# A change to a kernel

A Trainium2 kernel in raw Bass. Each change is traced through the code before it is run; then its result is given, and at the end why.

## The inputs

From the reference program:

~~~python
D_MODEL = 1024
BATCH = 1
SEQ = 1024
DEPTH = 1
DEC_BATCH = 8
DEC_SEQ = 4
PAST_LEN = 4096
PAGE_SIZE = 128
HEAD_DIM = 64
A_HEADS = 4
A_QK = 2 * HEAD_DIM
A_VDIM = 2 * HEAD_DIM
A_WIDTH = A_HEADS * A_VDIM
B_HEADS = 8
B_WIDTH = B_HEADS * HEAD_DIM
MIX_WIDTH = A_WIDTH + B_WIDTH
DILATIONS = ((128, 1), (512, 4), (2048, 16))
B_WINDOW = 2048
COL_SPLITS = (A_HEADS * A_QK, A_HEADS * A_QK, A_WIDTH, B_WIDTH, B_WIDTH, B_WIDTH)
IN_COLS = 2 * A_HEADS * A_QK + A_WIDTH + 3 * B_WIDTH
Q_BLOCK = 128
PEER_HEADS = 8
N_KEYS = 128
N_EXPERTS = N_KEYS * N_KEYS
PEER_TOPK = 16
D_KEY = 128
PEER_BLOCK = 128
RMS_EPS = 1e-6
NEG_INF = -1e30
kernel_name = 'hymba_diffattn_dilated_peer_step'
_drawn_inputs = setup_inputs
def setup_inputs(seed: int = 0) -> dict:
    key = jax.random.key(seed)
    ks = jax.random.split(key, 24)
    f32 = jnp.float32
    n_pages = PAST_LEN // PAGE_SIZE
    n_used = DEC_BATCH * n_pages
    n_phys = n_used + max(1, n_used // 4)
    buf = min(B_WINDOW, PAST_LEN)
    def nrm(k, shape, scale):
        return jax.random.normal(k, shape, f32) * scale
    def gain(k, n):
        return 1.0 + nrm(k, (DEPTH, n), 0.05)
    page_table = jax.random.permutation(ks[4], n_phys)[:n_used].reshape(DEC_BATCH, n_pages).astype(jnp.int32)
    return {
        'x_prompt': nrm(ks[0], (BATCH, SEQ, D_MODEL), 1.0),
        'x_sample': nrm(ks[1], (DEC_BATCH, DEC_SEQ, D_MODEL), 1.0),
        'cache_a_k': nrm(ks[2], (DEPTH, n_phys, PAGE_SIZE, A_HEADS, A_QK), 1.0),
        'cache_a_v': nrm(ks[3], (DEPTH, n_phys, PAGE_SIZE, A_HEADS, A_VDIM), 1.0),
        'page_table': page_table,
        'state_b_k': nrm(ks[5], (DEPTH, DEC_BATCH, buf, B_HEADS, HEAD_DIM), 1.0),
        'state_b_v': nrm(ks[6], (DEPTH, DEC_BATCH, buf, B_HEADS, HEAD_DIM), 1.0),
        'norm1_g': gain(ks[7], D_MODEL),
        'w_in': nrm(ks[8], (DEPTH, D_MODEL, IN_COLS), D_MODEL ** -0.5),
        'qnorm_a': gain(ks[9], HEAD_DIM),
        'knorm_a': gain(ks[10], HEAD_DIM),
        'lambda_q1': nrm(ks[11], (DEPTH, HEAD_DIM), 0.1),
        'lambda_k1': nrm(ks[12], (DEPTH, HEAD_DIM), 0.1),
        'lambda_q2': nrm(ks[13], (DEPTH, HEAD_DIM), 0.1),
        'lambda_k2': nrm(ks[14], (DEPTH, HEAD_DIM), 0.1),
        'subln_g': gain(ks[15], A_VDIM),
        'qnorm_b': gain(ks[16], HEAD_DIM),
        'knorm_b': gain(ks[17], HEAD_DIM),
        'w_out': nrm(ks[18], (DEPTH, MIX_WIDTH, D_MODEL), MIX_WIDTH ** -0.5),
        'norm2_g': gain(ks[19], D_MODEL),
        'peer_wq': nrm(ks[20], (DEPTH, D_MODEL, PEER_HEADS * D_KEY), D_MODEL ** -0.5),
        'peer_subkeys': nrm(ks[21], (DEPTH, PEER_HEADS, 2, N_KEYS, D_KEY // 2), (D_KEY // 2) ** -0.5),
        'peer_u': nrm(ks[22], (DEPTH, N_EXPERTS, D_MODEL), D_MODEL ** -0.5),
        'peer_v': nrm(ks[23], (DEPTH, N_EXPERTS, D_MODEL), 0.25),
    }
def setup_inputs(seed=0):
    import zlib
    import numpy as np
    out = dict(_drawn_inputs(seed))
    spreads = {}
    factors = {'qnorm_b': 4.096}
    for name, (base, spread) in spreads.items():
        noise = np.random.default_rng([zlib.crc32(name.encode()), seed]).standard_normal(out[name].shape)
        drawn = base * np.exp(spread * noise) if base else spread * noise
        out[name] = __import__('jax').numpy.asarray(drawn.astype(out[name].dtype))
    for name, factor in factors.items():
        out[name] = (out[name] * factor).astype(out[name].dtype)
    return out
~~~

## The kernel

This version passes the check below. Parts that the changes do not touch are left out, as marked.

~~~python
from contextlib import ExitStack
import numpy as np
import concourse.bass as bass
from concourse import mybir
F32 = mybir.dt.float32
F32R = mybir.dt.float32r
BF16 = mybir.dt.bfloat16
I32 = mybir.dt.int32
U32 = mybir.dt.uint32
ALU = mybir.AluOpType
ACT = mybir.ActivationFunctionType
AX_X = mybir.AxisListType.X
P = 128
D = 1024
KD = D // P
SEQ = 1024
DB, DQ = 8, 4
NS = DB * DQ
NT = SEQ + NS
TILES = -(-NT // P)
TP = TILES * P
COLS = 3072
SEG = 512
NSEG = COLS // SEG
HD = 64
EPS = 1e-6
NEG = -1e30
# ... lines 28 to 33 stand in the diff
    if not isinstance(value, int) or value > 0:
        eng.wait_ge(sem, value)
def turns(eng, n, body):
    body(0)
    if n > 1:
        with eng.Fori(1, n) as i:
            body(i)
# ... lines 41 to 59 left out
def project(nc, io, sems, ident, bank):
    with ExitStack() as ctx:
        def sb(name, shape, dt=F32):
            return ctx.enter_context(nc.sbuf_tensor(name, shape, dt))
        KH = KD // 2
        w_raw = sb("w_raw", [P, 2, KH, SEG])
        w = [[sb(f"w_{part}{r}", [P, 2, KH, SEG], F32R) for part in ("hi", "lo")] for r in range(2)]
        xn = sb("xn_T", [P, KD, TP])
        x = [[sb(f"x_{part}{r}", [P, KD, P], F32R) for part in ("hi", "lo")] for r in range(3)]
# ... lines 69 to 74 left out
        qkT = [sb(f"qk_T{r}", [P, 4, P]) for r in range(3)]
# ... lines 76 to 87 left out
        x_loaded = [sems(f"x_loaded{r}") for r in range(2)]
# ... lines 89 to 91 left out
        x_hi, x_lo = sems("x_hi_ready"), sems("x_lo_ready")
# ... lines 93 to 99 left out
        QK, K, V = (0, 1, 3, 4), (1, 4), (2, 5)
# ... lines 101 to 113 left out
        def tiles(eng, c, body, between=lambda half: None):
# ... lines 115 to 149 left out
                def store(m, slot):
                    r = ds(tile(m, slot) * P, P)
                    if c in V:
                        sp.wait_ge(h_ready, step(c, m, slot) + 1)
                        sp.dma_start(io["va" if c == 2 else "vb"][r, :], h[slot][:, :]).then_inc(h_stored[slot], 16)
                    else:
                        sp.wait_ge(qkT_ready, nth(c, m, slot) + 1)
                        if c in K:
                            sp.dma_start(io["ka" if c == 1 else "kb"][r, :], hn[slot][:, :]).then_inc(hn_stored[slot], 16)
                        at = 4 * QK.index(c)
                        sp.dma_start(io["qkT"][at:at + 4, :, r].rearrange("b p t -> p b t"), qkT[slot][:, :, :]).then_inc(qkT_stored[slot], 16)
# ... lines 161 to 181 left out
            def products(c, m, slot):
                pe.wait_ge(x_lo, step(c, m, slot) + 1)
                since(pe, h_ready, step(c, m, slot) - 1)
                for k in range(KD):
                    if k % KH == 0:
                        pe.wait_ge(w_lo, 2 * c + k // KH + 1)
                    for a, b in ((0, 0), (0, 1), (1, 0)):
                        ins = nc.tensor.matmul(bank[:, slot, :], x[slot][a][:, k, :], w[c % 2][b][:, k // KH, k % KH, :],
                                               start=(k == 0 and a == b), stop=(k == KD - 1 and a == 1))
                ins.then_inc(made, 1)
# ... lines 192 to 201 left out
                def body(m, slot):
                    products(c, m, slot)
                    t = to_prepare(c, m, slot, 2)
                    if t is not None:
                        transpose_x(t)
                    last = before(c, m, slot)
                    if last and last[0] in QK:
                        transpose_qk(*last)
# ... lines 210 to 260 left out
                def body(m, slot):
                    split_x(c, m, slot)
                    last = before(c, m, slot)
                    if last and last[0] in QK:
                        norm_qk(*last)
                    t = to_prepare(c, m, slot, 1)
                    if t is not None:
                        gain_xT(t)
                    t = to_prepare(c, m, slot, 2)
                    if t is not None:
                        scale_x(t, t % 2)
# ... lines 272 to 326 left out
QT = SEQ // P
NB = 2
def lambda_column(nc, io, sems, out):
    with ExitStack() as ctx:
        def sb(name, shape):
            return ctx.enter_context(nc.sbuf_tensor(name, shape, F32))
        lams = sb("lams", [P, 2, 2, HD])
        prod = sb("lam_prod", [P, 2, HD])
        dots = sb("lam_dots", [P, 2])
# ... lines 336 to 361 left out
def attend_prompt(nc, io, sems, ident, bank, neg_lam, mixer):
    a = mixer == "a"
    with ExitStack() as ctx:
        def sb(name, shape, dt=F32):
            return ctx.enter_context(nc.sbuf_tensor(f"{name}_{mixer}", shape, dt))
        def sem(name):
            return sems(f"{name}_{mixer}")
        MW = 1 if a else 2
# ... lines 370 to 382 left out
        gate = sb("gate", [P, 2 * NB * QT])
        loaded = [sem(f"pr_loaded{u}") for u in range(NB)]
# ... lines 385 to 388 left out
        step = sem("pr_step")
        w_ready = sem("w_ready")
        wT_in_psum = sem("wT_in_psum")
        wT_ready = sem("wT_ready")
# ... lines 393 to 398 stand in the diff
        TURN_GROUPS = NB * MW * sum(GROUPS)
        first_q, first_k = (0, 4) if a else (8, 12)
        v_rows = io["va"] if a else io["vb"]
# ... lines 402 to 405 left out
        def _(sp):
            sp.wait_ge(zeroed, 2 * NB)
            def load(turn, u):
                qt = io["qkT"][ds(turn * NB + (first_q + u), 1), :, 0:SEQ]
                for m in range(2):
                    half = slice(m * HD, (m + 1) * HD)
# ... lines 412 to 418 left out
            def store(turn, n):
                u, i = n // QT, n % QT
                sp.wait_ge(o_ready, turn * TURN_TILES + (n + 1))
                sp.dma_start(io["mix"][i * P:(i + 1) * P, ds(turn * (NB * P) + ((0 if a else SEG) + u * P), P)],
                             o[:, n % 2, :]).then_inc(o_stored[n % 2], 16)
            def turn_of(turn):
                for n in range(TURN_TILES):
                    store(turn, n)
                    if n % QT == QT - 1:
                        load(turn + 1, n // QT)
# ... lines 429 to 436 left out
        def _(pool):
# ... lines 438 to 443 stand in the diff
                u, i = n // QT, n % QT
                for m in range(2):
                    since(pe, s_biased, turn * (2 * TURN_TILES) + max(0, 2 * n + m - 1))
                    for c in range(0, (i + 1) * P, 512):
                        width = min(512, (i + 1) * P - c)
# ... lines 449 to 466 left out
            def weigh_values(turn, n):
                u, i = n // QT, n % QT
                since(pe, o_ready, turn * TURN_TILES + max(0, n - 1))
                width = P // MW
# ... lines 471 to 568 left out
            def turn_of(turn):
                exps(turn, 0)
                for n in range(TURN_TILES):
                    take_weights_T(turn, n)
                    if n + 1 < TURN_TILES:
                        exps(turn, n + 1)
            turns(act, TURNS, turn_of)
PR = P // 4
def attend_sample(nc, io, sems, ident, bank, neg_lam, mixer):
    a = mixer == "a"
    with ExitStack() as ctx:
        def sb(name, shape, dt=F32):
            return ctx.enter_context(nc.sbuf_tensor(f"{name}_s{mixer}", shape, dt))
        def sem(name):
            return sems(f"{name}_s{mixer}")
        TILES_OF = [4] * (PAGES // 4) if a else [2, 2, 2, 1]
# ... lines 585 to 590 left out
        width = SEG // heads
# ... lines 592 to 611 left out
        coef = sb("coef", [P, 1])
# ... lines 613 to 615 left out
        gate = sb("gate", [P, C + 1])
# ... lines 617 to 684 left out
            def store(b):
                pool.wait_ge(o_ready, b + 1)
                pool.dma_start(io["mix"][ds(b * DQ + SEQ, DQ), (0 if a else SEG):(SEG if a else D)], o[:, :]).then_inc(o_stored, 16)
# ... lines 688 to 759 left out
            def turn_of(b):
                for c in range(C):
                    scores(b + 1, c)
                    if c == LAG - 1:
                        transpose_exps(b)
                    if c >= LAG:
                        values(b, c - LAG)
                for c in range(C - LAG, C):
                    values(b, c)
                fold(b)
# ... lines 770 to 823 left out
            def turn_of(b):
                scale_output(b)
                blocks(b + 1)
                for c in range(C + 1):
                    bias_scores(b + 1, c)
                take_output(b)
# ... lines 830 to 850 left out
            def turn_of(b):
                take_exps_T(b)
                exps(b + 1)
            turns(act, DB - 1, turn_of)
            take_exps_T(DB - 1)
PH = 8
TOPK = 16
PICKS = PH * TOPK
def mix_and_route(nc, io, sems, ident, bank):
    with ExitStack() as ctx:
        def sb(name, shape, dt=F32):
            return ctx.enter_context(nc.sbuf_tensor(name, shape, dt))
# ... lines 863 to 865 left out
        iota = sb("iota_sb", [P, P])
# ... lines 867 to 879 left out
        hT = sb("h_T", [P, KD, P])
        xr = sb("h_scaled", [P, D])
        x2T = sb("x2_T", [P, KD, P])
# ... lines 883 to 886 left out
        at = sb("best_at", [P, 2 * PH, TOPK], U32)
# ... lines 888 to 898 left out
        picks = sb("picks", [P, 3, PH, TOPK])
        picksT = sb("picks_T", [P, 3, TP])
        gate = sb("gate4", [P, 24])
# ... lines 902 to 905 left out
        x_loaded = sems("x4_loaded")
# ... lines 907 to 935 left out
        picks_ready = sems("picks_ready")
# ... lines 937 to 942 stand in the diff
            sp.dma_start(g2T[:, :], io["g2"]).then_inc(consts_loaded, 16)
            sp.dma_start(subln[:, :], io["subln"]).then_inc(consts_loaded, 16)
            sp.wait_ge(zeroed, 1)
            for c in range(2):
                half = slice(c * HD, (c + 1) * HD)
# ... lines 948 to 953 left out
            def turn_of(t):
                sp.wait_ge(mT_in_psum, t * 2 + 2)
                sp.dma_start(m_rows[:, :], io["mix"][ds(t * P + P, P), :]).then_inc(m_loaded, 16)
                sp.wait_ge(h_ready, t + 1)
                sp.wait_ge(hT_ready, t * 2 + 2)
                sp.wait_ge(x2T_ready, t * 2 + 2)
# ... lines 960 to 966 stand in the diff
            sp.wait_ge(x2T_stored, 16 * TILES)
            sp.dma_start(io["hT"][:, :, (TILES - 1) * P:TP].rearrange("k p t -> p k t"), hT[:, :, :]).then_inc(hT_stored, 16)
            for n, cols in ((TILES - 1, slice(0, TP - P)), (TILES, slice(TP - P, TP))):
                sp.wait_ge(picksT_ready, n)
# ... lines 971 to 976 stand in the diff
# ... lines 977 to 1033 left out
        def _(act):
# ... lines 1035 to 1042 left out
            def front(t):
                for b in range(2):
                    act.wait_ge(mT_in_psum, t * 2 + b + 1)
                    dst = mT[:, 4 * b:4 * b + 4, :].rearrange("p k t -> p (k t)")
                    if b == 0:
                        nc.scalar.activation(dst, bank[:, b, :], ACT.Copy, scale=subln[:, 0:1]).then_inc(mT_ready, 1)
                    else:
                        nc.scalar.copy(dst, bank[:, b, :]).then_inc(mT_ready, 1)
                act.wait_ge(h_ready, t + 1)
                nc.scalar.activation(sq[:, :], h[:, :], ACT.Square, accum_out=hss[:, :]).then_inc(hss_ready, 1)
                act.wait_ge(hss_ready, t + 1)
# ... lines 1054 to 1059 stand in the diff
                    act.wait_ge(hT_in_psum, t * 2 + b + 1)
                    nc.scalar.copy(hT[:, 4 * b:4 * b + 4, :].rearrange("p k t -> p (k t)"), bank[:, b, :]).then_inc(hT_ready, 1)
# ... lines 1062 to 1090 left out
            def turn_of(t):
                front(t + 1)
                selection(t)
# ... lines 1094 to 1107 left out
        def _(dve):
            S_STEPS = 18
            def norm_mixed(t):
# ... lines 1111 to 1113 left out
                m4 = m_rows[:, 0:SEG].rearrange("p (h e) -> p h e", h=4)
                nc.vector.tensor_tensor(m4, m4, orstd[:, :].unsqueeze(2).broadcast_to([P, 4, P]), ALU.mult).then_inc(m_ready, 1)
            def add_residual(t):
# ... lines 1117 to 1122 stand in the diff
                nc.vector.reciprocal(hrstd[:, :], hstd[:, :]).then_inc(hrstd_ready, 1)
            def top16(n, src, rest, vals, idx, s, t, last_read):
# ... lines 1125 to 1127 left out
                for half in range(2):
                    part = slice(8 * half, 8 * half + 8)
# ... lines 1130 to 1145 left out
            def selection(t, s):
# ... lines 1147 to 1166 left out
                dve.wait_ge(s_step, now())
# ... lines 1168 to 1173 stand in the diff
                        onehot[c][:, :, :, :], side_f[:, c, :, :].unsqueeze(3).broadcast_to([P, PH, TOPK, TOPK]),
                        iota[:, 0:TOPK].unsqueeze(1).unsqueeze(1).broadcast_to([P, PH, TOPK, TOPK]),
                        ALU.is_equal).then_inc(place_equal, 1)
# ... lines 1177 to 1200 left out
            def turn_of(t):
                norm_mixed(t + 1)
                parts = iter((None, add_residual, invert_norm))
                for _ in selection(t, Steps()):
                    part = next(parts, None)
                    if part:
                        part(t + 1)
            turns(dve, TILES - 1, turn_of)
            for _ in selection(TILES - 1, Steps()):
                pass
# ... lines 1211 to 1228 stand in the diff
        gated_ready = sems("gated_ready")
# ... lines 1230 to 1340 stand in the diff
        h_loaded = sems("h5_loaded")
# ... lines 1342 to 1344 left out
        gelu_done = sems("gelu_done")
        weighed = sems("weighed")
        coef_hi, coef_lo = sems("coef_hi_ready"), sems("coef_lo_ready")
# ... lines 1348 to 1354 stand in the diff
            a_part(0, 0)
# ... lines 1356 to 1368 left out
        def _(sp):
            def load_gates(n, i):
                full = io["gates"][:, 0:PIECES * P * HALF].rearrange("p (q i t) -> p q (i t)", q=PIECES, i=P)
                sp.dma_start(g[n][:, 0:PIECES * HALF].rearrange("p (q t) -> p q t", q=PIECES),
                             full[:, :, ds(i * HALF, HALF)]).then_inc(g_loaded[n], 16)
                sp.dma_start(g[n][:, PIECES * HALF:], io["gates"][:, ds(i * REST + PIECES * P * HALF, REST)]).then_inc(g_loaded[n], 16)
            sp.dma_start(u_raw[0][:, :], io["u"][0, :, :]).then_inc(u_loaded[0], 16)
# ... lines 1376 to 1382 stand in the diff
                    if isinstance(s, int) and i == P - 1:
# ... lines 1384 to 1388 left out
            def load_v(s, r):
                if isinstance(s, int) and s == SUPER - 1:
                    return
                for j in range(BLK):
                    sp.wait_ge(v_lo, s * BLK + (j + 1))
                    sp.dma_start(v_raw[j][:, :], io["v"][:, ds(s * BLK + (BLK + j), 1), :].rearrange("p a d -> p (a d)")).then_inc(v_loaded[j], 16)
            pipeline(sp, load, load_v)
# ... lines 1396 to 1417 stand in the diff
                for j in range(BLK):
                    pe.wait_ge(u_hi, s * BLK + (j + 1))
                    pe.wait_ge(u_lo, s * BLK + (j + 1))
                    for c in range(TC):
                        n = j * TC + c
# ... lines 1423 to 1429 stand in the diff
            def outputs(s, r):
                pe.wait_ge(coef_lo, s * BLK + BLK)
                pe.wait_ge(v_lo, s * BLK + BLK)
# ... lines 1433 to 1443 left out
        def _(act):
            def split_u(i, j):
                act.wait_ge(u_loaded[j], 8 * i + (16 - 8 * j))
                since(act, a_in_psum, (i - 1) * TC)
                nc.scalar.copy(u[j][0][:, :], u_raw[j][:, :]).then_inc(u_hi, 1)
            def split_v(s):
                for j in range(BLK):
# ... lines 1451 to 1456 stand in the diff
                for j in range(BLK):
                    i = s * BLK + j
                    if not (isinstance(s, int) and i == P - 1):
                        split_u(i + 1, (j + 1) % BLK)
                    since(act, coef_lo, i - 1)
# ... lines 1462 to 1468 stand in the diff
        @block.vector
        def _(dve):
            def rest(out, raw, hi, ready):
# ... lines 1472 to 1475 left out
            def split_v(s):
                for j in range(BLK):
                    dve.wait_ge(v_hi, s * BLK + (j + 1))
                    rest(v[j][1][:, :], v_raw[j][:, :], v[j][0][:, :], v_lo)
# ... lines 1480 to 1485 stand in the diff
                for j in range(BLK):
# ... lines 1487 to 1513 stand in the diff
def build(nc, io, phases=9):
    with ExitStack() as ctx:
        bank = ctx.enter_context(nc.psum_tensor("banks", [P, 8, 512], F32))
# ... lines 1517 to 1520 left out
            def sems(name):
                own.append(nc.alloc_semaphore(name=name))
                return own[-1]
# ... lines 1524 to 1534 left out
            phase(attend_sample, ident, bank, neg_lam, "b")
# ... lines 1536 to 1542 stand in the diff
def slopes(n):
    return 2.0 ** (-8.0 * np.arange(1, n + 1) / n)
# ... lines 1545 to 1547 left out
def shape_constants():
# ... lines 1549 to 1553 left out
    new = np.arange(DQ)
# ... lines 1555 to 1577 left out
def lay_out(inp):
# ... lines 1579 to 1584 left out
    rows = state_rows()
    tiles_b = len(rows) // P
    kb = a["state_b_k"][0][:, rows].reshape(DB, tiles_b, P, 4, P)
    vb = a["state_b_v"][0][:, rows].reshape(DB, tiles_b, P, SEG)
    m = {
# ... lines 1590 to 1596 left out
        "cache_v": a["cache_a_v"][0].reshape(n_phys, P, SEG),
        "page_table": a["page_table"].reshape(1, -1),
        "win_k": c(kb.transpose(0, 4, 1, 3, 2)).reshape(DB, P, tiles_b * SEG),
# ... lines 1600 to 1613 stand in the diff
    nc = bacc.Bacc("TRN2", target_bir_lowering=False, num_devices=1)
    arrays = lay_out(inputs)
    io = {}
    for name, arr in arrays.items():
        io[name] = nc.dram_tensor(f"in_{name}", arr.shape, mybir.dt.from_np(arr.dtype), kind="ExternalInput").ap()
    for name, shape in OUTS.items():
        io[name] = nc.dram_tensor(f"out_{name}", shape, F32, kind="ExternalOutput").ap()
    for name, shape in SCRATCH.items():
        io[name] = nc.dram_tensor(f"scratch_{name}", shape, F32).ap()
# ... lines 1623 to 1629 stand in the diff
    (kbp, _), (vbp, _) = new("kb", HD), new("vb", HD)
    window = (1, DB, STATE, 8, HD)
    return (y[:SEQ].reshape(1, SEQ, D), y[SEQ:].reshape(DB, DQ, D), kap, vap, kas, vas,
            kbp, vbp, o["win_k_out"].reshape(window), o["win_v_out"].reshape(window))
~~~

## The check

Each version is built for the chip and then run in the instruction-level simulator with its race detector on. The run must end, and the outputs must be finite and agree with the reference within bounds. A version can fail by a data race, a semaphore race, a deadlock, NaN or inf, wrong values, a read of memory that it has not written, or a refusal by the build. The simulator fills memory that was never written with NaN and refuses most reads of bytes that still belong to an earlier tile.

## Change 1, to the kernel above

~~~diff
--- before.py
+++ after.py
@@ -28,6 +28,9 @@
 PAST, PAGE, STATE = 4096, 128, 2048
 PAGES = PAST // PAGE
 LAM_INIT = 0.8 - 0.6
+GT = 3
+D0 = GT * P
+ND = NT - D0
 DILATIONS = ((128, 1), (512, 4), (2048, 16))
 ds = bass.ds
 def since(eng, sem, value):
@@ -393,6 +396,7 @@
         o_in_psum = sem("o_in_psum")
         o_ready = sem("o_ready")
         o_stored = [sem(f"o_stored{par}") for par in range(2)]
+        window_moved = sem("window_moved")
         TURNS = UNITS // NB
         TURN_TILES = NB * QT
         GROUPS = [-(-(i + 1) // 4) for i in range(QT)]
@@ -438,6 +442,15 @@
             for u in range(NB):
                 for m in range(2):
                     nc.gpsimd.memset(q[u][(1 - m) * HD:(2 - m) * HD, m, :], 0.0).then_inc(zeroed, 1)
+            state, out, new = ("state_k", "win_k_out", "kb") if a else ("state_v", "win_v_out", "vb")
+            move = (STATE - DQ) * SEG
+            src, dst = (io[x].rearrange("b s c -> b (s c)") for x in (state, out))
+            pool.dma_start(dst[:, move:], io[new][SEQ:NT, :].rearrange("(b q) c -> b (q c)", q=DQ)).then_inc(window_moved, 16)
+            for b in range(DB):
+                pool.wait_ge(window_moved, 16 * (b + 1))
+                pool.dma_start(dst[b, 0:move].rearrange("(a c) -> a c", a=64),
+                               src[b, DQ * SEG:].rearrange("(a c) -> a c", a=64)).then_inc(window_moved, 16)
+            pool.wait_ge(window_moved, 16 * (DB + 1))
         @block.tensor
         def _(pe):
             def scores(turn, n):
@@ -937,6 +950,8 @@
         picks_in_psum = sems("picks_in_psum")
         picksT_ready = sems("picksT_ready")
         picksT_stored = sems("picksT_stored")
+        h_rows_stored, xr_rows_stored = sems("h_rows_stored"), sems("xr_rows_stored")
+        picks_rows_stored = sems("picks_rows_stored")
         block = ctx.enter_context(nc.Block())
         @block.sync
         def _(sp):
@@ -960,7 +975,14 @@
                 sp.dma_start(x_rows[:, :], io["x"][ds(t * P + P, P), :]).then_inc(x_loaded, 16)
                 sp.dma_start(io["hT"][:, :, ds(t * P, P)].rearrange("k p t -> p k t"), hT[:, :, :]).then_inc(hT_stored, 16)
                 sp.dma_start(io["x2T"][:, :, ds(t * P, P)].rearrange("k p t -> p k t"), x2T[:, :, :]).then_inc(x2T_stored, 16)
+                sp.dma_start(io["h_rows"][ds(t * P, P), :], h[:, :]).then_inc(h_rows_stored, 16)
+                sp.dma_start(io["xr_rows"][ds(t * P, P), :], xr[:, :]).then_inc(xr_rows_stored, 16)
+                if not (isinstance(t, int) and t == 0):
+                    sp.wait_ge(picks_ready, t)
+                    sp.dma_start(io["picks_rows"][ds(t * P - P, P), :], picks[:, :, :, :].rearrange("p c h s -> p (c h s)")).then_inc(picks_rows_stored, 16)
             turns(sp, TILES - 1, turn_of)
+            sp.wait_ge(picks_ready, TILES - 1)
+            sp.dma_start(io["picks_rows"][(TILES - 2) * P:(TILES - 1) * P, :], picks[:, :, :, :].rearrange("p c h s -> p (c h s)")).then_inc(picks_rows_stored, 16)
             sp.wait_ge(hT_ready, 2 * TILES)
             sp.wait_ge(x2T_ready, 2 * TILES)
             sp.dma_start(io["x2T"][:, :, (TILES - 1) * P:TP].rearrange("k p t -> p k t"), x2T[:, :, :]).then_inc(x2T_stored, 16)
@@ -971,6 +993,9 @@
                 sp.dma_start(io["picksT"][:, :, cols], picksT[:, :, cols]).then_inc(picksT_stored, 16)
             sp.wait_ge(hT_stored, 16 * TILES)
             sp.wait_ge(picksT_stored, 32)
+            sp.wait_ge(h_rows_stored, 16 * (TILES - 1))
+            sp.wait_ge(xr_rows_stored, 16 * (TILES - 1))
+            sp.wait_ge(picks_rows_stored, 16 * (TILES - 1))
         @block.tensor
         def _(pe):
             def front(t):
@@ -1054,6 +1079,7 @@
                 nc.scalar.activation(hstd[:, :], hss[:, :], ACT.Sqrt, bias=eps[:, :], scale=1.0 / D).then_inc(hstd_ready, 1)
                 act.wait_ge(hrstd_ready, t + 1)
                 since(act, x2T_in_psum, t * 2)
+                since(act, xr_rows_stored, t * 16)
                 nc.scalar.activation(xr[:, :], h[:, :], ACT.Copy, scale=hrstd[:, 0:1]).then_inc(xr_ready, 1)
                 since(act, hT_stored, t * 16)
                 for b in range(2):
@@ -1117,6 +1143,7 @@
                 dve.wait_ge(h_in_psum, t + 1)
                 dve.wait_ge(x_loaded, t * 16 + 16)
                 since(dve, hT_in_psum, t * 2)
+                since(dve, h_rows_stored, t * 16)
                 nc.vector.tensor_tensor(h[:, :], bank[:, 2:4, :].rearrange("p b c -> p (b c)"), x_rows[:, :], ALU.add).then_inc(h_ready, 1)
             def invert_norm(t):
                 dve.wait_ge(hstd_ready, t + 1)
@@ -1168,6 +1195,7 @@
                 nc.vector.tensor_copy(side_f[:, :, :, :].rearrange("p c h s -> p (c h s)"),
                                       side[:, :, :, :].rearrange("p c h s -> p (c h s)")).then_inc(s_step, s.up())
                 since(dve, picks_in_psum, t)
+                since(dve, picks_rows_stored, 0 if isinstance(t, int) and t == 0 else 16 * t)
                 dve.wait_ge(s_step, now())
                 for c in range(2):
                     nc.vector.tensor_tensor(
@@ -1211,18 +1239,18 @@
 E_GROUP = 8
 RING = 4
 HALF = P // 2
-PIECES = NT // HALF
-REST = NT % HALF
+PIECES = ND // HALF
+REST = ND % HALF
 def spread_gates(nc, io, sems, bank, x2):
     with ExitStack() as ctx:
         def sb(name, shape, dt=F32):
             return ctx.enter_context(nc.sbuf_tensor(name, shape, dt))
         iota = sb("iota5", [P, P])
-        picksT = sb("picks_T5", [P, 3, TP])
+        picksT = sb("picks_T5", [P, 3, ND])
         row1 = [sb(f"onehot_i1_{r}", [P, E_GROUP, P]) for r in range(RING)]
         row2 = [sb(f"gated_i2_{r}", [P, E_GROUP, P]) for r in range(RING)]
         stage = [sb(f"stage{r}", [P, P * HALF]) for r in range(2)]
-        gate = sb("gate5", [P, P // E_GROUP])
+        x2_raw = sb("x2_raw", [P, ND])
         picks_loaded = sems("picks_loaded")
         places_ready = sems("places_ready")
         plain_ready = sems("plain_ready")
@@ -1230,111 +1258,108 @@
         rows_used = sems("rows_used")
         staged = sems("staged")
         stored = [sems(f"stage_stored{r}") for r in range(2)]
-        x2_raw = sb("x2_raw", [P, NT])
         x_loaded = sems("x5_loaded")
         x_hi, x_lo = sems("x2_hi_ready"), sems("x2_lo_ready")
+        GROUPS = ND // E_GROUP
         PER_PIECE = HALF // E_GROUP
-        PER_TURN = 2 * PER_PIECE
-        assert PIECES // 2 == KD
+        X_EVERY = GROUPS // KD
+        def split_here(g):
+            return g // X_EVERY if g % X_EVERY == 2 and g // X_EVERY < KD else None
         block = ctx.enter_context(nc.Block())
-        def tiles(eng, body):
-            turns(eng, PIECES // 2, lambda t: body(t, PER_TURN))
-            body(PIECES // 2, REST // E_GROUP)
         @block.sync
         def _(sp):
             sp.dma_start(iota[:, :], io["iota"]).then_inc(picks_loaded, 16)
-            sp.dma_start(picksT[:, :, :], io["picksT"]).then_inc(picks_loaded, 16)
-            sp.dma_start(x2_raw[:, :], io["x2T"][0, :, 0:NT]).then_inc(x_loaded, 16)
-            def load_x(t):
-                sp.wait_ge(x_lo, t + 1)
-                sp.dma_start(x2_raw[:, :], io["x2T"][ds(t + 1, 1), :, 0:NT].rearrange("a p t -> (a p) t")).then_inc(x_loaded, 16)
-            def store(t):
-                for r in range(2):
-                    sp.wait_ge(staged, t * PER_TURN + (r + 1) * PER_PIECE)
-                    sp.dma_start(io["gates"][:, ds(t * (2 * P * HALF) + r * (P * HALF), P * HALF)],
-                                 stage[r][:, :]).then_inc(stored[r], 16)
-            def turn_of(t):
-                load_x(t)
-                store(t)
-            turns(sp, KD - 1, turn_of)
-            store(KD - 1)
-            sp.wait_ge(staged, PIECES * PER_PIECE + REST // E_GROUP)
-            sp.dma_start(io["gates"][:, PIECES * P * HALF:], stage[0][:, 0:P * REST]).then_inc(stored[0], 16)
-            sp.wait_ge(stored[0], 16 * (PIECES // 2 + 1))
-            sp.wait_ge(stored[1], 16 * (PIECES // 2))
+            sp.dma_start(picksT[:, :, :], io["picksT"][:, :, D0:NT]).then_inc(picks_loaded, 16)
+            sp.dma_start(x2_raw[:, :], io["x2T"][0, :, D0:NT]).then_inc(x_loaded, 16)
+            pieces = [(q, HALF) for q in range(PIECES)] + ([(PIECES, REST)] if REST else [])
+            k = 1
+            for q, width in pieces:
+                done = q * PER_PIECE + width // E_GROUP
+                while k < KD and (k - 1) * X_EVERY + 2 < done:
+                    sp.wait_ge(x_lo, k)
+                    sp.dma_start(x2_raw[:, :], io["x2T"][k, :, D0:NT]).then_inc(x_loaded, 16)
+                    k += 1
+                sp.wait_ge(staged, done)
+                sp.dma_start(io["gates"][:, q * P * HALF:q * P * HALF + P * width],
+                             stage[q % 2][:, 0:P * width]).then_inc(stored[q % 2], 16)
+            for r in range(2):
+                sp.wait_ge(stored[r], 16 * len(pieces[r::2]))
         @block.vector
         def _(dve):
             dve.wait_ge(picks_loaded, 32)
-            def one_hots(t, groups):
-                for g in range(groups):
-                    since(dve, rows_used, t * PER_TURN + (g - RING + 1))
-                    toks = ds(t * P + g * E_GROUP, E_GROUP)
-                    nc.vector.memset(gate[:, g:g + 1], 0.0)
-                    if g == 2 and groups == PER_TURN:
-                        dve.wait_ge(x_hi, t + 1)
-                        nc.vector.tensor_tensor(x2[1][:, ds(t, 1), :].rearrange("p a t -> p (a t)"), x2_raw[:, :],
-                                                x2[0][:, ds(t, 1), :].rearrange("p a t -> p (a t)").bitcast(F32),
-                                                ALU.subtract).then_inc(x_lo, 1)
-                    for c, row, ready in ((1, row2, plain_ready), (0, row1, places_ready)):
-                        nc.vector.tensor_tensor(row[g % RING][:, :, :], iota[:, :].unsqueeze(1).broadcast_to([P, E_GROUP, P]),
-                                                picksT[:, c, toks].unsqueeze(2).broadcast_to([P, E_GROUP, P]),
-                                                ALU.is_equal).then_inc(ready, 1)
-            tiles(dve, one_hots)
+            for g in range(GROUPS):
+                since(dve, rows_used, g - RING + 1)
+                toks = slice(g * E_GROUP, (g + 1) * E_GROUP)
+                k = split_here(g)
+                if k is not None:
+                    dve.wait_ge(x_hi, k + 1)
+                    nc.vector.tensor_tensor(x2[1][:, k, :], x2_raw[:, :], x2[0][:, k, :].bitcast(F32),
+                                            ALU.subtract).then_inc(x_lo, 1)
+                for c, row, ready in ((1, row2, plain_ready), (0, row1, places_ready)):
+                    nc.vector.tensor_tensor(row[g % RING][:, :, :], iota[:, :].unsqueeze(1).broadcast_to([P, E_GROUP, P]),
+                                            picksT[:, c, toks].unsqueeze(2).broadcast_to([P, E_GROUP, P]),
+                                            ALU.is_equal).then_inc(ready, 1)
         @block.gpsimd
         def _(pool):
             pool.wait_ge(picks_loaded, 32)
-            def gated(t, groups):
-                for g in range(groups):
-                    pool.wait_ge(plain_ready, t * PER_TURN + (g + 1))
-                    toks = ds(t * P + g * E_GROUP, E_GROUP)
-                    nc.gpsimd.tensor_tensor(row2[g % RING][:, :, :], row2[g % RING][:, :, :],
-                                            picksT[:, 2, toks].unsqueeze(2).broadcast_to([P, E_GROUP, P]),
-                                            ALU.mult).then_inc(gated_ready, 1)
-            tiles(pool, gated)
+            for g in range(GROUPS):
+                pool.wait_ge(plain_ready, g + 1)
+                toks = slice(g * E_GROUP, (g + 1) * E_GROUP)
+                nc.gpsimd.tensor_tensor(row2[g % RING][:, :, :], row2[g % RING][:, :, :],
+                                        picksT[:, 2, toks].unsqueeze(2).broadcast_to([P, E_GROUP, P]),
+                                        ALU.mult).then_inc(gated_ready, 1)
         @block.tensor
         def _(pe):
-            def products(t, groups):
-                for g in range(groups):
-                    pe.wait_ge(places_ready, t * PER_TURN + (g + 1))
-                    pe.wait_ge(gated_ready, t * PER_TURN + (g + 1))
-                    since(pe, staged, t * PER_TURN + max(0, g - 3))
-                    for j in range(E_GROUP):
-                        ins = nc.tensor.matmul(bank[:, 2 * (g % 4) + j // 4, (j % 4) * P:(j % 4 + 1) * P],
-                                               row1[g % RING][:, j, :], row2[g % RING][:, j, :], start=True, stop=True)
-                    ins.then_inc(rows_used, 1)
-            tiles(pe, products)
+            for g in range(GROUPS):
+                pe.wait_ge(places_ready, g + 1)
+                pe.wait_ge(gated_ready, g + 1)
+                since(pe, staged, g - 3)
+                for j in range(E_GROUP):
+                    ins = nc.tensor.matmul(bank[:, 2 * (g % 4) + j // 4, (j % 4) * P:(j % 4 + 1) * P],
+                                           row1[g % RING][:, j, :], row2[g % RING][:, j, :], start=True, stop=True)
+                ins.then_inc(rows_used, 1)
         @block.scalar
         def _(act):
-            def take_products(t, groups):
-                if groups == PER_TURN:
-                    act.wait_ge(x_loaded, t * 16 + 16)
-                    nc.scalar.copy(x2[0][:, ds(t, 1), :].rearrange("p a t -> p (a t)"), x2_raw[:, :]).then_inc(x_hi, 1)
-                width = HALF if groups == PER_TURN else REST
-                for g in range(groups):
-                    r, at = g // PER_PIECE, g % PER_PIECE * E_GROUP
-                    act.wait_ge(rows_used, t * PER_TURN + (g + 1))
-                    if at == 0:
-                        since(act, stored[r], t * 16)
-                    src = bank[:, 2 * (g % 4):2 * (g % 4) + 2, :].rearrange("p b (t i) -> p i (b t)", i=P)
-                    dst = stage[r][:, 0:P * width].rearrange("p (i t) -> p i t", i=P)
-                    nc.scalar.copy(dst[:, :, at:at + E_GROUP], src).then_inc(staged, 1)
-            tiles(act, take_products)
+            for g in range(GROUPS):
+                k = split_here(g)
+                if k is not None:
+                    act.wait_ge(x_loaded, k * 16 + 16)
+                    nc.scalar.copy(x2[0][:, k, :], x2_raw[:, :]).then_inc(x_hi, 1)
+                q, at = g // PER_PIECE, g % PER_PIECE * E_GROUP
+                width = HALF if q < PIECES else REST
+                act.wait_ge(rows_used, g + 1)
+                if at == 0:
+                    since(act, stored[q % 2], 16 * (q // 2))
+                src = bank[:, 2 * (g % 4):2 * (g % 4) + 2, :].rearrange("p b (t i) -> p i (b t)", i=P)
+                dst = stage[q % 2][:, 0:P * width].rearrange("p (i t) -> p i t", i=P)
+                nc.scalar.copy(dst[:, :, at:at + E_GROUP], src).then_inc(staged, 1)
 BLK = 2
 SUPER = P // BLK
-TC = 3
-CH = NT // TC
+TC = 2
+CH = ND // TC
 def run_experts(nc, io, sems, bank, x2):
     with ExitStack() as ctx:
         def sb(name, shape, dt=F32):
             return ctx.enter_context(nc.sbuf_tensor(name, shape, dt))
-        yT = sb("y_T", [P, KD, NT])
+        yT = sb("y_T", [P, KD, ND])
         u_raw = [sb(f"u_raw{j}", [P, KD * P]) for j in range(BLK)]
         u = [[sb(f"u_{part}{j}", [P, KD * P], F32R) for part in ("hi", "lo")] for j in range(BLK)]
         v_raw = [sb(f"v_raw{j}", [P, D]) for j in range(BLK)]
         v = [[sb(f"v_{part}{j}", [P, D], F32R) for part in ("hi", "lo")] for j in range(BLK)]
-        g = [sb(f"gates{j}", [P, NT]) for j in range(BLK)]
-        w = [sb(f"gelu{j}", [P, NT]) for j in range(BLK)]
-        coef = [[[sb(f"coef_{part}{r}{j}", [P, NT], F32R) for part in ("hi", "lo")] for j in range(BLK)] for r in range(2)]
+        g = [sb(f"gates{j}", [P, ND]) for j in range(BLK)]
+        w = [sb(f"gelu{j}", [P, ND]) for j in range(BLK)]
+        coef = [[[sb(f"coef_{part}{r}{j}", [P, ND], F32R) for part in ("hi", "lo")] for j in range(BLK)] for r in range(2)]
+        PK = P // SUPER
+        UNITS_S = PK * GT
+        picks = sb("picks_tok", [P, GT, 3, P])
+        expert = sb("expert_tok", [P, GT, P], U32)
+        x_tok = sb("x_tok", [P, GT, D])
+        y_tok = sb("y_tok", [P, GT, D])
+        u_tok = [sb(f"u_tok{r}", [P, D]) for r in range(GT)]
+        v_tok = [sb(f"v_tok{r}", [P, D]) for r in range(GT)]
+        dots = [sb(f"dots{r}", [P, PK, GT]) for r in range(2)]
+        share = sb("share", [P, PK, GT])
+        gate = sb("gate6", [P, 1 + UNITS_S])
         u_loaded = [sems(f"u_loaded{j}") for j in range(BLK)]
         g_loaded = [sems(f"g_loaded{j}") for j in range(BLK)]
         v_loaded = [sems(f"v_loaded{j}") for j in range(BLK)]
@@ -1348,7 +1373,15 @@
         y_in_psum = sems("y_in_psum")
         y_added = sems("y_added")
         y_stored = sems("y_stored")
-        window_moved = sems("window_moved")
+        tok_loaded = sems("tok_loaded")
+        tok_step = sems("tok_step")
+        experts_ready = sems("experts_ready")
+        u_tok_loaded = [sems(f"u_tok_loaded{r}") for r in range(GT)]
+        v_tok_loaded = [sems(f"v_tok_loaded{r}") for r in range(GT)]
+        dotted = sems("dotted")
+        dots_gelu = sems("dots_gelu")
+        share_ready = sems("share_ready")
+        v_tok_added = sems("v_tok_added")
         AN, YN = BLK * TC, KD * TC
         block = ctx.enter_context(nc.Block())
         def pipeline(eng, a_part, y_part):
@@ -1376,7 +1409,7 @@
             sp.dma_start(v_raw[0][:, :], io["v"][:, 0, :]).then_inc(v_loaded[0], 16)
             sp.dma_start(v_raw[1][:, :], io["v"][:, 1, :]).then_inc(v_loaded[1], 16)
             load_gates(0, 0)
-            sp.dma_start(yT[:, :, :], io["hT"][:, :, 0:NT].rearrange("k p t -> p k t")).then_inc(h_loaded, 16)
+            sp.dma_start(yT[:, :, :], io["hT"][:, :, D0:NT].rearrange("k p t -> p k t")).then_inc(h_loaded, 16)
             def load(s, r):
                 for j in range(BLK):
                     i, n = s * BLK + j, (j + 1) % BLK
@@ -1396,22 +1429,39 @@
             for k in range(KD):
                 sp.wait_ge(y_added, SUPER * YN - (KD - 1 - k) * TC)
                 sp.dma_start(io["yT"][k, :, :], yT[:, k, :]).then_inc(y_stored, 16)
-            sp.wait_ge(y_stored, 16 * KD)
+            sp.wait_ge(v_tok_added, SUPER * UNITS_S)
+            sp.dma_start(io["y_rows"].rearrange("(n p) d -> p n d", p=P), y_tok[:, :, :]).then_inc(y_stored, 16)
+            sp.wait_ge(y_stored, 16 * (KD + 1))
         @block.gpsimd
         def _(pool):
-            move = (STATE - DQ) * SEG
-            pool.wait_ge(h_loaded, 16)
-            n = 0
-            for state, out, new in (("state_k", "win_k_out", "kb"), ("state_v", "win_v_out", "vb")):
-                src, dst = (io[x].rearrange("b s c -> b (s c)") for x in (state, out))
-                pool.dma_start(dst[:, move:], io[new][SEQ:NT, :].rearrange("(b q) c -> b (q c)", q=DQ)).then_inc(window_moved, 16)
-                for b in range(DB):
-                    n += 1
-                    pool.wait_ge(window_moved, 16 * n)
-                    pool.dma_start(dst[b, 0:move].rearrange("(a c) -> a c", a=64),
-                                   src[b, DQ * SEG:].rearrange("(a c) -> a c", a=64)).then_inc(window_moved, 16)
-                n += 1
-                pool.wait_ge(window_moved, 16 * n)
+            rows = slice(0, D0)
+            pool.dma_start(picks[:, :, :, :].rearrange("p n c k -> p n (c k)"),
+                           io["picks_rows"][rows, :].rearrange("(n p) c -> p n c", p=P)).then_inc(tok_loaded, 16)
+            pool.dma_start(u_tok[0][:, :], io["g2_row"].partition_broadcast(P).rearrange("p a d -> p (a d)")).then_inc(tok_loaded, 16)
+            pool.dma_start(x_tok[:, :, :], io["xr_rows"][rows, :].rearrange("(n p) d -> p n d", p=P)).then_inc(tok_loaded, 16)
+            pool.dma_start(y_tok[:, :, :], io["h_rows"][rows, :].rearrange("(n p) d -> p n d", p=P)).then_inc(tok_loaded, 16)
+            def fetch(table, buf, n, loaded):
+                k, tile = n // GT, n % GT
+                pool.indirect_dma_start(
+                    out=buf[tile][:, :], out_offset=None, in_=io[table],
+                    in_offset=bass.IndirectOffsetOnAxis(ap=expert[:, tile, k:k + 1], axis=0)).then_inc(loaded[tile], 16)
+            def fetch_u(s, half):
+                for n in range(s * UNITS_S + half * GT, s * UNITS_S + (half + 1) * GT):
+                    since(pool, dotted, n - GT + 1)
+                    fetch("u_rows", u_tok, n, u_tok_loaded)
+            def fetch_v(s, half):
+                for n in range(s * UNITS_S + half * GT, s * UNITS_S + (half + 1) * GT):
+                    since(pool, v_tok_added, n - GT + 1)
+                    fetch("v_rows", v_tok, n, v_tok_loaded)
+            pool.wait_ge(experts_ready, 1)
+            for s in range(2):
+                for half in range(PK):
+                    fetch_u(s, half)
+            for s in range(SUPER):
+                for half in range(PK):
+                    fetch_v(s, half)
+                    if s + 2 < SUPER:
+                        fetch_u(s + 2, half)
         @block.tensor
         def _(pe):
             def activations(s, r):
@@ -1423,7 +1473,7 @@
                         since(pe, gelu_done, s * AN + (n - 3))
                         for k in range(KD):
                             for a, b in ((0, 0), (0, 1), (1, 0)):
-                                ins = nc.tensor.matmul(bank[:, (AN * r + n) % 4, 0:CH], u[j][a][:, k * P:(k + 1) * P],
+                                ins = nc.tensor.matmul(bank[:, n % 4, 0:CH], u[j][a][:, k * P:(k + 1) * P],
                                                        x2[b][:, k, c * CH:(c + 1) * CH], start=(k == 0 and a == b),
                                                        stop=(k == KD - 1 and a == 1))
                         ins.then_inc(a_in_psum, 1)
@@ -1451,6 +1501,9 @@
                     act.wait_ge(v_loaded[j], s * 16 + 16)
                     since(act, y_in_psum, s * YN)
                     nc.scalar.copy(v[j][0][:, :], v_raw[j][:, :]).then_inc(v_hi, 1)
+            def gelu_dots(s, r):
+                act.wait_ge(dotted, s * UNITS_S + UNITS_S)
+                nc.scalar.activation(dots[r][:, :, :], dots[r][:, :, :], ACT.Gelu).then_inc(dots_gelu, 1)
             def gelus(s, r):
                 if not (isinstance(s, int) and s == 0):
                     split_v(s - 1)
@@ -1462,7 +1515,11 @@
                     for c in range(TC):
                         n = j * TC + c
                         act.wait_ge(a_in_psum, s * AN + (n + 1))
-                        nc.scalar.activation(w[j][:, c * CH:(c + 1) * CH], bank[:, (AN * r + n) % 4, 0:CH], ACT.Gelu).then_inc(gelu_done, 1)
+                        nc.scalar.activation(w[j][:, c * CH:(c + 1) * CH], bank[:, n % 4, 0:CH], ACT.Gelu).then_inc(gelu_done, 1)
+                    act.wait_ge(weighed, i + 1)
+                    since(act, y_in_psum, s * YN - YN)
+                    nc.scalar.copy(coef[r][j][0][:, :], w[j][:, :]).then_inc(coef_hi, 1)
+                gelu_dots(s, r)
             split_u(0, 0)
             pipeline(act, gelus, lambda s, r: None)
             split_v(SUPER - 1)
@@ -1480,6 +1537,26 @@
             def coef_rest(i, r, j):
                 dve.wait_ge(coef_hi, i + 1)
                 rest(coef[r][j][1][:, :], w[j][:, :], coef[r][j][0][:, :], coef_lo)
+            def dot(s, r, n):
+                k, tile = n // GT, n % GT
+                dve.wait_ge(u_tok_loaded[tile], s * (16 * PK) + 16 * (k + 1))
+                since(dve, dots_gelu, s - 1)
+                nc.vector.memset(gate[:, 1 + n:2 + n], 0.0)
+                nc.vector.tensor_tensor_reduce(u_tok[tile][:, :], u_tok[tile][:, :], x_tok[:, tile, :], 1.0, 0.0, ALU.mult, ALU.add,
+                                               dots[r][:, k, tile:tile + 1]).then_inc(dotted, 1)
+            def shares(s, r):
+                dve.wait_ge(dots_gelu, s + 1)
+                since(dve, v_tok_added, s * UNITS_S)
+                nc.vector.tensor_tensor(share[:, :, :], dots[r][:, :, :],
+                                        picks[:, :, 2, ds(s * PK, PK)].rearrange("p n k -> p k n"), ALU.mult).then_inc(share_ready, 1)
+                dve.wait_ge(share_ready, s + 1)
+            def add_tok(s, n):
+                k, tile = n // GT, n % GT
+                dve.wait_ge(v_tok_loaded[tile], s * (16 * PK) + 16 * (k + 1))
+                since(dve, v_tok_added, s * UNITS_S + (n - GT + 1))
+                out = y_tok[:, tile, :]
+                nc.vector.scalar_tensor_tensor(out, v_tok[tile][:, :], share[:, k, tile:tile + 1], out,
+                                               ALU.mult, ALU.add).then_inc(v_tok_added, 1)
             def weigh(s, r):
                 if not (isinstance(s, int) and s == 0):
                     split_v(s - 1)
@@ -1487,27 +1564,41 @@
                     i = s * BLK + j
                     if not (isinstance(s, int) and i == P - 1):
                         split_u(i + 1, (j + 1) % BLK)
+                    for n in range(j * UNITS_S // BLK, (j + 1) * UNITS_S // BLK):
+                        dot(s, r, n)
                     dve.wait_ge(gelu_done, s * AN + (j + 1) * TC)
                     dve.wait_ge(g_loaded[j], s * 32 + 32)
                     nc.vector.tensor_tensor(w[j][:, :], w[j][:, :], g[j][:, :], ALU.mult).then_inc(weighed, 1)
-                    dve.wait_ge(weighed, i + 1)
-                    since(dve, y_in_psum, s * YN - YN)
-                    nc.vector.tensor_copy(coef[r][j][0][:, :], w[j][:, :]).then_inc(coef_hi, 1)
-                    if j < BLK - 1 or (isinstance(s, int) and s == 0):
-                        coef_rest(i, r, j)
+                    if j:
+                        coef_rest(i - 1, r, j - 1)
+                if isinstance(s, int) and s == 0:
+                    coef_rest(BLK - 1, r, BLK - 1)
             def add(s, r):
+                last = isinstance(s, int) and s == SUPER - 1
                 since(dve, y_added, s * YN)
+                shares(s, r)
+                done = 0
                 for n in range(YN):
                     k, c = n // TC, n % TC
                     dve.wait_ge(y_in_psum, s * YN + (n + 1))
                     out = yT[:, k, c * CH:(c + 1) * CH]
                     nc.vector.tensor_tensor(out, out, bank[:, 4 + n % 4, 0:CH], ALU.add).then_inc(y_added, 1)
-                    if n == 2 and not (isinstance(s, int) and s == SUPER - 1):
+                    if n == 2 and not last:
                         coef_rest(s * BLK + (2 * BLK - 1), 1 - r, BLK - 1)
+                    while done < UNITS_S * (n + 1) // YN:
+                        add_tok(s, done)
+                        done += 1
             def add_last(s, r):
                 if isinstance(s, int) and s == SUPER - 1:
                     split_v(s)
                 add(s, r)
+            dve.wait_ge(tok_loaded, 64)
+            nc.vector.scalar_tensor_tensor(expert[:, :, :], picks[:, :, 0, :], float(P), picks[:, :, 1, :],
+                                           ALU.mult, ALU.add).then_inc(tok_step, 1)
+            for tile in range(GT):
+                nc.vector.tensor_tensor(x_tok[:, tile, :], x_tok[:, tile, :], u_tok[0][:, :], ALU.mult).then_inc(tok_step, 1)
+            dve.wait_ge(tok_step, 1 + GT)
+            nc.vector.memset(gate[:, 0:1], 0.0).then_inc(experts_ready, 1)
             split_u(0, 0)
             dve.wait_ge(h_loaded, 16)
             pipeline(dve, weigh, add_last)
@@ -1536,7 +1627,7 @@
         if phases >= 4:
             phase(mix_and_route, ident, bank)
             with ExitStack() as later:
-                x2 = [later.enter_context(nc.sbuf_tensor(f"x2_{part}", [P, KD, NT], F32R)) for part in ("hi", "lo")]
+                x2 = [later.enter_context(nc.sbuf_tensor(f"x2_{part}", [P, KD, ND], F32R)) for part in ("hi", "lo")]
                 phase(spread_gates, bank, x2)
                 if phases >= 5:
                     phase(run_experts, bank, x2)
@@ -1600,14 +1691,15 @@
         "win_v": c(vb.transpose(0, 2, 1, 3)).reshape(DB, P, tiles_b * SEG),
         "state_k": a["state_b_k"].reshape(DB, STATE, SEG), "state_v": a["state_b_v"].reshape(DB, STATE, SEG),
         "sub_keys": c(a["peer_subkeys"][0].transpose(1, 3, 0, 2)).reshape(P, 8, P),
+        "u_rows": a["peer_u"][0], "v_rows": a["peer_v"][0], "g2_row": a["norm2_g"],
         "u": c(a["peer_u"][0].reshape(P, P, KD, P).transpose(1, 3, 2, 0)).reshape(P, P, KD * P),
         "v": a["peer_v"][0].reshape(P, P, D),
     }
     m.update(shape_constants())
     return m
 OUTS = {"ka": (TP, SEG), "va": (TP, SEG), "kb": (TP, SEG), "vb": (TP, SEG),
-        "win_k_out": (DB, STATE, SEG), "win_v_out": (DB, STATE, SEG), "yT": (KD, P, NT)}
-SCRATCH = {"qkT": (16, P, TP), "mix": (TP, D), "picksT": (P, 3, TP), "gates": (P, P * NT), "hT": (KD, P, TP), "x2T": (KD, P, TP)}
+        "win_k_out": (DB, STATE, SEG), "win_v_out": (DB, STATE, SEG), "yT": (KD, P, ND), "y_rows": (D0, D)}
+SCRATCH = {"qkT": (16, P, TP), "mix": (TP, D), "picksT": (P, 3, TP), "gates": (P, P * ND), "h_rows": (TP, D), "xr_rows": (TP, D), "picks_rows": (TP, 3 * P), "hT": (KD, P, TP), "x2T": (KD, P, TP)}
 def kernel(**inputs):
     import concourse.bacc as bacc
     from concourse.bass_utils import run_bass_kernel_spmd as run
@@ -1623,7 +1715,7 @@
     build(nc, io)
     got = run(nc, [{f"in_{k}": v for k, v in arrays.items()}], core_ids=[0]).results[0]
     o = {name: np.asarray(got[f"out_{name}"]) for name in OUTS}
-    y = o["yT"].reshape(D, NT).T
+    y = np.concatenate([o["y_rows"], o["yT"].reshape(D, ND).T])
     new = lambda name, width: (o[name][:SEQ].reshape(1, 1, SEQ, -1, width),
                                o[name][SEQ:NT].reshape(1, DB, DQ, -1, width))
     (kap, kas), (vap, vas) = new("ka", P), new("va", P)
~~~

### Trace

1. Hunks in order.
 - Constants: GT=3, D0=384, NT=1056, ND=672.
 - `attend_prompt`: semaphore `window_moved`; the window copy now runs on the Pool, K in mixer a and V in mixer b.
 - `mix_and_route`: DRAM `h_rows`, `xr_rows`, `picks_rows`, three semaphores, waits on SP, ACT and DVE.
 - `spread_gates`: cut to 672 tokens, loops unrolled, `gate5` memsets gone.
 - `run_experts`: TC=2, CH=336, eleven token buffers or groups of buffers, new semaphores, Pool gathers, coef hi moved to ACT, DVE dots and adds.
 - x2 width, inputs, OUTS, SCRATCH, final concatenate.

2. Window copy. The tail DMA brings `window_moved` to 16; trip b=0 waits 16, b=3 waits 64, b=7 waits 128, and the end waits 144 = 16*9. Only one DMA is in flight on the semaphore. Tail `move:` and bodies `0:move` are disjoint. `kb` and `vb` come from `project`, an earlier phase. Each mixer's semaphore has its own name. The removed `h_loaded` wait on the Pool has no consumer left there. Closed.

3. h and xr stores. SP at turn t waits h_ready t+1 and x2T_ready 2t+2, then issues both stores. Is xr complete? x2T is made from PE transposes of xr (`x2T_in_psum`), so x2T_ready 2t+2 follows xr of tile t. Overwrites: `since(dve, h_rows_stored, t * 16)` before h of tile t, and `since(act, xr_rows_stored, t * 16)` before xr. Tile 1 waits 16, tile 8 waits 128; SP issues eight stores (tiles 0..7). Each semaphore has one store in flight, as the next store needs the next h or xr. Closed.

4. picks stores. Turn t≥1 waits picks_ready t and stores tile t-1 at `t * P - P`; after the loop tile 7 goes out. Total eight, 128. DVE `selection(t)` waits 16t: t=1 needs tile 0's store in SP turn 1, t=8 needs the post-loop store. Can this cycle? SP turn t needs front(t) and selection(t-1), both earlier than selection(t) on ACT and DVE. `add_residual(t+1)`, inside selection(t), needs h store t, which precedes the picks wait in that turn. No cycle. The increments of `picks_ready` are in lines left out; the store is right if there is one per tile after the last of the three parts, as `picksT_ready` counts. That remains unseen.

5. `spread_gates` counts. PIECES=10, REST=32, GROUPS=84, PER_PIECE=8, X_EVERY=10; splits fall at g=2,12,...,72, k=0..7. SP q=0: done=8, waits x_lo 1, loads k=1. q=1: done=16, 12<16, waits x_lo 2. q=7: done=64, 62<64, loads k=7, before g=72. Could SP block ACT? ACT at g=12 waits x_loaded 32, loaded at q=0; DVE at g=12 waits x_hi 2, which ACT issues without needing group 12. No cycle.
 Rings: g=4 waits rows_used 1, g=83 waits 80. PE waits staged g-3 for bank pair g%4. Stage: q=2 waits stored[0] 16; q=10 waits 80, five stores. End waits are 96 and 80 for 6 and 5 pieces. The last offset is 81920+4096=86016=128*672.
 The dropped memsets wrote only `gate`; the waits ahead of them remain. Closed.

6. Space in `run_experts`, per partition: x2 43008, yT 21504, u_raw 8192, u 16384, v_raw 8192, v 16384, g and w 10752, coef 21504, picks 4608, expert 1536, x_tok, y_tok, u_tok and v_tok 49152, small about 100: about 201.3 KB in bytes (201316). With ident about 201900. The Trainium skill's SBUF page gives about 208 KiB usable, 212992. Roughly 11 KB are free.

7. Banks. AN=4, so `n % 4` equals the old expression; n reuses the bank of n-4, guarded by gelu_done s*4+n-3. CH=336 is 1344 bytes, within a bank. YN=16 remains a multiple of 4. The outputs body is left out in part.

8. Coef move. ACT waits `weighed` i+1, then y_in_psum (s-1)*16, so outputs of s-2 have released coef[r]. DVE `coef_rest` waits coef_hi i+1, which also orders w after the multiply. The gelu of w[j] waits coef_lo i-1, covering the read by i-2. Low-part order: 0,1 in weigh(0), 2 in weigh(1), 3 in add(0), 4 in weigh(2). ACT at i=5 wants 4 low parts, through index 3, done in add(0), before weigh(2). outputs(1) wants 4, also there. No cycle.

9. Token prologue. Four DMAs reach 64 and DVE waits the full count. expert = i1*128+i2 (at most 16383) matches `u`'s transpose, whose first axis is i2 and last i1. x_tok is multiplied by g2 from u_tok[0]; only after tok_step 4 does `experts_ready` let the Pool overwrite u_tok[0]. Rows xr_rows, h_rows and picks_rows 0..383 are all written.

10. Gathers. Unit n: k=n//3, tile=n%3. Unit 3 waits dotted 1, releasing unit 0's buffer; unit 767 waits 765. u_tok_loaded[tile] at step s reaches 32s+16(k+1), one gather in flight per buffer. v is the same with v_tok_added.
 Pool order: u(0), u(1), then v(0,0), u(2,0), v(0,1), u(2,1). u unit 11 needs nine dots, within weigh(1). u unit 14 needs 12, all weigh(1), ahead of add(0). v unit 5 needs three adds in add(0). u unit 17 needs 15, in weigh(2), whose units 12..14 are already fetched. add(1) comes after weigh(2). Does the FIFO Pool stall? No wait points forward.

11. Dots and shares. dots[r] at step s waits dots_gelu s-1, so gelu of s-2 is done; shares(s-2) ran earlier on DVE and was waited through share_ready. Gelu waits dotted 6s+6, shares waits dots_gelu s+1. share is rewritten after v_tok_added 6s. y_tok tile waits n-2 adds, covering n-3. The add loop releases 6*(n+1)//16 units: one at n=2, six at n=15.
 Question: if the pipeline's y_part starts with a register s of 0, the wait value 6s+n-2 would be negative. The body of `pipeline` is left out after `a_part(0, 0)`, so this is not decided.

12. Operands. DVE writes U32 from fp32 arithmetic, GELU runs in place on a 3-D SBUF tile, and indirect DMA is on GpSimd, where the Trainium skill's DMA page puts it. The reduce's output shape matches u_tok and its accumulator is [P,1]. All start at partition 0.

13. End. SP waits v_tok_added 384, stores y_rows, and waits y_stored 144 for nine stores. Concatenation gives 384+672=1056 rows in token order.

14. No printed line fails. The riskiest new access is the gather into u_tok while DVE multiplies it in place, closed by `since(pool, dotted, n - GT + 1)`. The residue is the unseen `picks_ready` increments and the pipeline's start. The forecast is a pass.

Verdict before the run: it passes the check (chance of passing: 73 in 100).

### Result

The version passed the check. It also gave the right result on a Trainium2 chip.

## Why change 1 passed

A near version deadlocked:

~~~text
DeadlockException: Deadlock detected!
simulate(): machine quiescent with 48 timeline(s) still parked — deadlock:
  core 0 I-14177: parked on SemWait { wait: SyncWait { sync_type: semaphore, id: 131, ant_name: Some("v_tok_added"), wait_mode: sem_ge_imm, wait_value: Some(1), wait_reg: None }, receive_overhead_ns: 8 }
  core 0 I-17428: parked on SemWait { wait: SyncWait { sync_type: semaphore, id: 117, ant_name: Some("y_added"), wait_mode: sem_ge_imm, wait_value: Some(1), wait_reg: None }, receive_overhead_ns: 29 }
~~~

From that version to this one:

~~~diff
--- before.py
+++ after.py
@@ -1446,14 +1446,21 @@
                     out=buf[tile][:, :], out_offset=None, in_=io[table],
                     in_offset=bass.IndirectOffsetOnAxis(ap=expert[:, tile, k:k + 1], axis=0)).then_inc(loaded[tile], 16)
+            def fetch_u(s, half):
+                for n in range(s * UNITS_S + half * GT, s * UNITS_S + (half + 1) * GT):
+                    since(pool, dotted, n - GT + 1)
+                    fetch("u_rows", u_tok, n, u_tok_loaded)
+            def fetch_v(s, half):
+                for n in range(s * UNITS_S + half * GT, s * UNITS_S + (half + 1) * GT):
+                    since(pool, v_tok_added, n - GT + 1)
+                    fetch("v_rows", v_tok, n, v_tok_loaded)
             pool.wait_ge(experts_ready, 1)
-            for n in range(P * GT):
-                since(pool, dotted, n - GT + 1)
-                fetch("u_rows", u_tok, n, u_tok_loaded)
-                if n >= UNITS_S:
-                    since(pool, v_tok_added, n - UNITS_S - GT + 1)
-                    fetch("v_rows", v_tok, n - UNITS_S, v_tok_loaded)
-            for n in range(P * GT - UNITS_S, P * GT):
-                since(pool, v_tok_added, n - GT + 1)
-                fetch("v_rows", v_tok, n, v_tok_loaded)
+            for s in range(2):
+                for half in range(PK):
+                    fetch_u(s, half)
+            for s in range(SUPER):
+                for half in range(PK):
+                    fetch_v(s, half)
+                    if s + 2 < SUPER:
+                        fetch_u(s + 2, half)
         @block.tensor
         def _(pe):
~~~

The easiest place to break was the single Pool queue, which feeds both gathers and waits in program order. `add(0)` makes the first `v_tok_added`, and on DVE it appears to follow `weigh(1)` (`pipeline`'s body is left out). So all 12 dots of steps 0 and 1 must be fed before the Pool waits for an add.

The passing code does that: `for s in range(2):` fetches u units 0 to 11 first, needing at most `dotted` 9. v units 0 to 2 then need no add, and v units 3 to 5 need 1 to 3, all from `add(0)`. `fetch_u(s + 2, half)` follows each half, so units 12 to 17 wait on at most three adds of `add(0)`, and `weigh(2)` can run.

The near version led by `UNITS_S` = 6 units. At n = 9 it fetched u unit 9, then waited `n - UNITS_S - GT + 1` = 1. That is the message's `v_tok_added` wait for 1. u units 10 and 11 stood behind it, so `weigh(1)` never finished its dots and `add(0)` never began. The parked `y_added` wait for 1 is likely a consequence, since `add` makes that too. The rule, in-order waits on one queue, comes from the code and the message.

The trace in hindsight. The forecast was right. Step 10 decided it: it walked the Pool order and found units 0 to 11 ahead of `add(0)`.

False: step 10, "unit 767 waits 765": `SUPER` × `UNITS_S` = 64 × 6 = 384 units, so the last is 383 and waits 381 (step 13 has 384). Step 1, "eleven token buffers or groups": the diff adds nine groups, picks, expert, x_tok, y_tok, u_tok, v_tok, dots, share and gate.

Steps 4, 8, 10 and 11 rest partly on left-out lines: the `picks_ready` increments and the body of `pipeline`. The pass settles both doubts for this program, the negative wait value included.

To carry over. When one in-order queue feeds two stages of a software pipeline, count how many units the earlier stage consumes before the later one first signals, and check that all of them are issued before the first wait on that signal.
